# A change to a kernel

A Trainium2 kernel in Tile. Each change is traced through the code before it is run; then its result is given, and at the end why.

## The inputs

From the reference program:

~~~python
D_MODEL = 1024
BATCH = 1
SEQ = 512
DEPTH = 2
CHUNK = 64
MEM_LEN = 256
Q_BLOCK = 128
RMS_EPS = 1e-6
NEG_INF = -1e30
FOX_HEAD_DIM = 64
FOX_HEADS = (D_MODEL // 2) // FOX_HEAD_DIM
DIFF_QK_DIM = 64
DIFF_V_DIM = 2 * DIFF_QK_DIM
DIFF_HEADS = (D_MODEL // 2) // DIFF_V_DIM
ATTN_IN_WIDTH = 3 * FOX_HEADS * FOX_HEAD_DIM + FOX_HEADS + DIFF_HEADS * (4 * DIFF_QK_DIM + DIFF_V_DIM)
MLSTM_HEADS = 4
MLSTM_V_DIM = D_MODEL // MLSTM_HEADS
MLSTM_QK_DIM = MLSTM_V_DIM // 2
MLSTM_CONV = 4
MLSTM_IN_WIDTH = 2 * MLSTM_HEADS * MLSTM_QK_DIM + 2 * MLSTM_HEADS * MLSTM_V_DIM + 2 * MLSTM_HEADS
XATTN_HEADS = 4
XATTN_HEAD_DIM = D_MODEL // XATTN_HEADS
D_FF = 256 * math.ceil(8 * D_MODEL / 3 / 256)
FFN_CONV = 3
N_EVEN = (DEPTH + 1) // 2
N_ODD = DEPTH // 2
kernel_name = "fox_diff_mlstm_convffn_hybrid"
~~~

The reference program's inputs, by name, type and shape:

~~~text
x: float32 [1, 512, 1024]
mem: float32 [1, 256, 1024]
mix_norm: float32 [2, 1024]
xattn_norm: float32 [2, 1024]
mem_norm: float32 [2, 1024]
ffn_norm: float32 [2, 1024]
attn_w_in: float32 [1, 1024, 3080]
attn_fox_bf: float32 [1, 8]
diff_lq1: float32 [1, 64]
diff_lk1: float32 [1, 64]
diff_lq2: float32 [1, 64]
diff_lk2: float32 [1, 64]
diff_subln: float32 [1, 128]
attn_w_out: float32 [1, 1024, 1024]
mlstm_w_in: float32 [1, 1024, 3080]
mlstm_conv_qk: float32 [1, 4, 1024]
mlstm_b_i: float32 [1, 4]
mlstm_b_f: float32 [1, 4]
mlstm_head_norm: float32 [1, 1024]
mlstm_w_out: float32 [1, 1024, 1024]
xattn_wq: float32 [2, 1024, 1024]
xattn_wkv: float32 [2, 1024, 2048]
xattn_wo: float32 [2, 1024, 1024]
ffn_w_up: float32 [2, 1024, 5632]
ffn_conv_w: float32 [2, 3, 5632]
ffn_conv_b: float32 [2, 5632]
ffn_w_down: float32 [2, 2816, 1024]
final_norm: float32 [1024]
~~~

## The kernel

This version passes the check below. Parts that the changes do not touch are left out, as marked.

~~~python
import math
import numpy as np
import concourse.bass as bass
import concourse.tile as tile
from concourse import mybir
from concourse.masks import make_identity
F32 = mybir.dt.float32
F32R = mybir.dt.float32r
I32 = mybir.dt.int32
AF = mybir.ActivationFunctionType
ALU = mybir.AluOpType
AX = mybir.AxisListType
P = 128
SEQ = 512
DM = 1024
KB8 = DM // P
MEM = 256
DFF = 2816
NPAIR = DFF // P
CHUNKS = [(0, 4), (4, 4), (8, 4), (12, 4), (16, 6)]
SEVEN = (4, 5, 6, 7, 8, 9, 10, 11, 12, 13, 14, 15, 16, 17, 18, 19, 20, 21)
# ... lines 22 to 28 stand in the diff
BIG = 1e30
OFF = 16
BANKS = {"s": ("s", 2), "b": ("s", 2), "w": ("w", 2), "t": ("w", 2)}
FOX_Q, FOX_K, FOX_V, FOX_F, DIF_Q, DIF_K, DIF_V = 0, 512, 1024, 1536, 1544, 2056, 2568
VEC = {}
_at = 0
for _name, _n in (
    ("mix", 16), ("xat", 16), ("mem", 16), ("ffn", 16), ("fin", 8),
    ("cw", 2 * 3 * 44), ("cb", 2 * 44), ("mcw", 4 * 8), ("hn", 8), ("sub", 1),
    ("foxb", 1), ("bi", 1), ("bf", 1), ("lam", 256),
):
    VEC[_name] = (_at, _n)
    _at += _n
NVEC = _at
class Item:
    def __init__(self, fn, dur, deps, prio, take, free, chain, pre, after, order, load, st):
        self.fn, self.dur, self.deps, self.prio, self.st = fn, dur, list(deps), prio, st
        self.take, self.free, self.chain, self.pre, self.after = take, free, chain, pre, after
        self.order, self.load = [o for o in order if o is not None], load
        self.ready = None
class Plan:
    def __init__(self, prev=None, hold=(), **res):
        self.items = []
        self.t = prev.t if prev else 0.0
        self.eng = dict(prev.eng) if prev else {"A": 0.0, "D": 0.0, "G": 0.0}
        self.res = {k: [0.0] * n for k, n in res.items()}
        self.banks = {b: 0.0 for b in range(4) if b not in hold}
        self.res["acc"] = self.banks.values()
    def add(self, fn, dur=0.0, deps=(), prio=None, take=(), free=(), chain=(), pre=(), after=0.0, order=(), load=(), st=None):
        it = Item(fn, dur, [d for d in deps if d is not None], len(self.items) if prio is None else prio, take, free, chain, pre, after, order, load, st)
        it.n = len(self.items)
        self.items.append(it)
        return it
    def run(self):
        todo = sorted(self.items, key=lambda i: (i.prio, i.n))
        eng, t = self.eng, self.t
        while todo:
            soon, pick = float("inf"), None
            held = set()
            for i in todo:
                if any(d.ready is None for d in i.deps + i.order) or held & set(i.take):
                    continue
                held |= set(i.take)
                if any(len(self.res[r]) < i.take.count(r) for r in i.take):
                    continue
                at = max([i.after] + [d.ready for d in i.deps] + [sorted(self.res[r])[i.take.count(r) - 1] for r in i.take])
                if at <= t:
                    pick = i
                    break
                soon = min(soon, at)
            if pick is None:
                assert soon < float("inf"), [(i.n, i.prio, i.take) for i in todo[:10]]
                t = soon
                continue
            todo.remove(pick)
            for r in pick.take:
                if r == "acc":
                    b = min(self.banks, key=self.banks.get)
                    del self.banks[b]
                    pick.st.setdefault("banks", []).append(b)
                else:
                    self.res[r].remove(min(self.res[r]))
            for e, d in pick.pre:
                eng[e] = max(eng[e], t - 4.0) + d
            t += pick.dur
            u = t + (0.1 if pick.chain else 0.0)
            for e, d in pick.chain:
                u = max(u, eng[e]) + d
                eng[e] = u
                u += 0.06
            for e, d in pick.load:
                eng[e] = max(eng[e], t) + d
            pick.ready = u
            pick.fn()
            for r in pick.free:
                if r == "acc":
                    self.banks[pick.st["banks"].pop(0)] = u
                else:
# ... lines 107 to 113 stand in the diff
        self.deps = [d for d in deps if d is not None]
        self.take, self.free = take, free
        self.end = None
        self.narrow, self.block = False, None
class Sched:
    def __init__(self, **res):
        self.tasks = []
        self.slots = {r: [0.0] * n for r, n in res.items()}
        self.turn = {r: 0 for r in res}
    def add(self, eng, dur, fn, deps, prio, take=(), free=(), lat=0.25):
        t = Task(eng, dur, fn, deps, prio, take, free, lat)
        t.n = len(self.tasks)
        self.tasks.append(t)
        return t
    def slot(self, r):
        s = self.slots[r]
        if r == "acc":
            return min(range(len(s)), key=lambda i: s[i])
        return self.turn[r] % len(s)
    def run(self):
        order = sorted(self.tasks, key=lambda t: (t.prio, t.n))
        todo = {}
        want = {r: [] for r in self.slots}
        for t in order:
            todo.setdefault(t.eng, []).append(t)
        for t in self.tasks:
            for r, _ in t.take:
                want[r].append(t)
        now = {e: 0.0 for e in todo}
        inf = float("inf")
        idle = 0.0
        done = []
        while any(todo.values()):
            best = None
            for e, ts in todo.items():
                soon, pick = inf, None
                for t in ts[:120]:
                    at = 0.0 if e == "-" else now[e]
                    ok = True
                    for d in t.deps:
                        if d.end is None:
                            ok = False
                            break
                        at = max(at, d.end + (0.0 if d.eng == e else d.lat))
                    if not ok:
                        continue
                    for r, _ in t.take:
                        if want[r][0] is not t:
                            ok = False
                            break
                        at = max(at, self.slots[r][self.slot(r)])
                    if not ok or at == inf:
                        continue
                    if at < soon - 1e-6:
                        soon, pick = at, t
                if pick is not None and (best is None or soon < best[0]):
                    best = (soon, e, pick)
            assert best is not None, [(e, t.n, t.prio, [d.n for d in t.deps if d.end is None], t.take) for e, ts in todo.items() for t in ts[:3]]
            at, e, t = best
            todo[e].remove(t)
            if e == "PE":
                idle += at - now[e]
            t.start, t.end = at, at + t.dur
            now[e] = t.end
            for r, st in t.take:
                want[r].pop(0)
                s = self.slot(r)
                self.turn[r] += 1
                self.slots[r][s] = inf
                st["_" + r] = s
            for r, st in t.free:
                self.slots[r][st["_" + r]] = t.end + 0.1
            done.append(t)
# ... lines 187 to 191 left out
        for t in done:
            if t.fn:
                t.fn()
class Builder:
# ... lines 196 to 206 left out
    def til(self, pool, tag, shape=(P, 512), dtype=F32, bufs=None):
        return pool.tile(list(shape), dtype, tag=tag, name=self.nm(tag), bufs=bufs or 2)
# ... lines 209 to 243 left out
    def p_proj(self, pl, src, xs, evac, chain, deps=(), kdeps=None, edeps=(), prio=None, n=SEQ, nk=KB8, order=None, etake=(), per=2, eorder=(), load=(), off=0):
        order = order or list(range(nk))
        st = {}
        last = None
        cuts = list(range(0, nk, per)) + ([nk - 1] if per == 2 and nk > 6 else [])
        for c, e in zip(cuts, cuts[1:] + [nk]):
            ks = order[c:e]
            def fn(c=c, ks=ks):
                if c == 0:
                    st["w"] = self.weight(src, nk * P, off)
                    st["ps"] = self.acc_bank(st["banks"][0])
                (wh, wl), (xh, xl) = st["w"], xs()
                for j, k in enumerate(ks):
                    s = slice(k * P, (k + 1) * P)
                    self.mm3(st["ps"][:, :n], wh[:, s], wl[:, s], xh[k][:, :n], xl[k][:, :n], c + j == 0, c + j == nk - 1)
            d = list(deps) if c == 0 else [last]
# ... lines 260 to 262 left out
            last = pl.add(
                fn, 3 * len(ks) * MM * n / 512, d, prio, take=("acc", "wt") if first else (), free=("wt",) if e == nk else (),
                pre=(("A", 0.12 * nk), ("D", 0.14 * nk)) if first else (), st=st,
            )
        return pl.add(lambda: evac(st["ps"]), 0, [last, *edeps], prio, take=etake, free=("acc",), chain=chain, order=eorder, load=load, st=st)
    def p_proj_tok(self, pl, src, xs, ntok, evac, deps=(), kdeps=None, edeps=(), prio=None, n=512, etake=(), ready=None):
# ... lines 269 to 271 left out
        for k in range(KB8):
            def fn(k=k):
                c, k2 = divmod(k, per)
                if k2 == 0:
                    st["w"] = ready if ready and c == 0 else self.weight(src[c], off=0 if n == 512 else 48)
                if k == 0:
                    st["ps"] = [self.acc_bank(b) for b in st["banks"]]
                (wh, wl), (xh, xl) = st["w"], xs()
                mm = self.nc.tensor.matmul
                ws = slice(k2 * n, (k2 + 1) * n)
                for t in range(ntok):
                    ps = st["ps"][t][:, :n]
                    ts = slice(t * P, (t + 1) * P)
                    mm(ps, xh[k][:, ts], wh[:, ws], start=(k == 0), stop=False)
                    mm(ps, xh[k][:, ts], wl[:, ws], start=False, stop=False)
                    mm(ps, xl[k][:, ts], wh[:, ws], start=False, stop=(k == 7))
            first = k % per == 0
            last = pl.add(
                fn, 3 * ntok * MM * n / 512, [*deps, last, *(kdeps or {}).get(k, [])], prio,
                take=(("acc",) * ntok if k == 0 else ()) + (("wt",) if first else ()),
                free=("wt",) if k % per == per - 1 else (), pre=(("A", 0.95), ("D", 1.14)) if first else (), st=st,
            )
        return [
            pl.add(
                lambda t=t: evac(t, st["ps"][t][:, :n]), 0, [last, *edeps], prio, take=etake if t == 0 else (), free=("acc",),
                chain=(("A", 0.1 + 0.4 * n / 512), ("D", 0.07 + 0.6 * n / 512)), st=st,
# ... lines 298 to 300 left out
    def p_norm(self, pl, state, n, done, scale, eps, fin, deps=(), prio=None, after=0.0, fdeps=(), chain=(("A", 0.5),)):
# ... lines 302 to 306 left out
        a = pl.add(one, 0.4 * n / 512, deps, prio, take=("s",), free=("s",), chain=(("D", 2.3),), after=after)
        return pl.add(two, 0.5 * n / 512, [a, *fdeps], prio, take=("s",), free=("s",), chain=chain)
    def x_norm(self, pl, prio=0, after=0.0, deps=()):
        def fin(r, rb):
            self.r, self.rb = r, rb
        return self.p_norm(pl, self.state, SEQ, (self.sp, "rb", 1), 1.0 / DM, EPS, fin, deps, prio, after)
    def xs(self):
        return self.xh, self.xl
    def p_out(self, pl, src, mixed, kdeps, gain, gi, order, prio, reload=False, order0=None):
        state = {}
        done = []
        for m in range(KB8):
            e = self.p_proj(
                pl, src[m], mixed, lambda ps, m=m: self.xadd(m, ps, reload), (("D", 0.6),), kdeps=kdeps, order=order, prio=prio + m
            )
            done.append(
                pl.add(lambda m=m: self.xprep(m, gain, gi, state), 0, [e], prio + m, chain=(("A", 0.52), ("D", 0.66), ("A", 0.52)), order=[order0])
# ... lines 324 to 389 left out
    def first_squares(self, k, st):
# ... lines 391 to 395 left out
        if k in (1, 4):
            st["t"] = self.til(self.mp, "pt", (P, 1536), bufs=3)
# ... lines 398 to 464 left out
    def p_gate(self, pl, weights, w, evac, kdeps=None, edeps=(), prio=0):
        st = {}
        last = None
        for k in range(KB8):
            def fn(k=k):
                if k == 0:
                    st["g"] = weights()
                    st["ps"] = self.bank("w")
                mm = self.nc.tensor.matmul
                mm(st["ps"][:w, :], st["g"][:, k, :], self.xh[k][:], start=(k == 0), stop=False)
                mm(st["ps"][:w, :], st["g"][:, k, :], self.xl[k][:], start=False, stop=(k == 7))
            last = pl.add(fn, 2 * MM, [last, *(kdeps or {}).get(k, [])], prio, take=("w",) if k == 0 else ())
        return pl.add(lambda: evac(st["ps"]), 0, [last, *edeps], prio, free=("w",), chain=(("A", 0.5), ("D", 0.6), ("D", 0.6), ("D", 0.4)))
# ... lines 478 to 496 left out
        nc.vector.tensor_tensor(out=l, in0=l, in1=e, op=ALU.add)
        nc.vector.scalar_tensor_tensor(out=z, in0=z, scalar=0.0, in1=l, op0=ALU.min, op1=ALU.subtract)
        f = g(tc)
        nc.vector.tensor_tensor_scan(out=f, data0=self.ones[:h, 0:1].to_broadcast([h, SEQ]), data1=z, initial=0.0, op0=ALU.mult, op1=ALU.add)
        return f
    def split_rows(self, pool, *rows):
        t = pool.tile([P, SEQ], F32R, name=self.nm("rows"))
        self.nc.gpsimd.memset(t[:].bitcast(F32), 0.0)
        for n, v in enumerate(rows):
            h = v.shape[0]
            hi, lo = t[64 * n : 64 * n + h, :], t[64 * n + 32 : 64 * n + 32 + h, :]
            self.nc.scalar.copy(hi, v)
            part = self.til(self.sp, "sqt")
            self.nc.scalar.copy(part[:h, :], hi.bitcast(F32))
            self.nc.vector.tensor_tensor(out=lo, in0=v, in1=part[:h, :], op=ALU.subtract)
        return t
    def bcast_row(self, rows, c):
        ps = self.bank("b")
        s = self.til(self.sp, "sel", (P, P), F32R)
        self.nc.vector.tensor_copy(s[:], self.selc[:, c : c + 1].to_broadcast([P, P]))
        self.nc.tensor.matmul(ps[:], s[:], rows[:], start=True, stop=True)
        return ps
    def q_parts(self, ps):
        nc, mp = self.nc, self.mp
        tq = self.til(mp, "tmp")
        nc.vector.scalar_tensor_tensor(out=tq[:], in0=ps[:], scalar=-0.125, in1=self.rb[:], op0=ALU.mult, op1=ALU.mult)
        out = []
        for s in range(2):
            a, b = slice(64 * s, 64 * s + 64), slice(64 - 64 * s, 128 - 64 * s)
            qa = self.til(mp, f"qa{s}", dtype=F32R, bufs=2)
            nc.scalar.copy(qa[a, :], tq[a, :])
            self.sub(qa[b, :], tq[a, :], qa[a, :])
            out.append(qa)
        return out
    def k_parts(self, ps, par):
        nc, mp = self.nc, self.mp
        tk = self.til(mp, "tmp")
        nc.vector.tensor_tensor(out=tk[:], in0=ps[:], in1=self.rb[:], op=ALU.mult)
        out = []
        for s in range(2):
            a, b = slice(64 * s, 64 * s + 64), slice(64 - 64 * s, 128 - 64 * s)
            ka = self.til(mp, f"ka{s}", dtype=F32R, bufs=2)
            kb = self.kbt[s][par]
            nc.scalar.copy(ka[a, :], tk[a, :])
            nc.scalar.copy(ka[b, :], tk[a, :])
            self.sub(kb[a, :], tk[a, :], ka[a, :])
            out.append((ka, kb))
        return out
    def p_qk(self, pl, dq, dk, par, kdeps, edeps, prio):
        st = {}
        q = self.p_proj(
            pl, dq, self.xs, lambda ps: st.update(q=self.q_parts(ps)), (("D", 0.66), ("A", 0.52), ("D", 0.6), ("D", 0.6)), load=(("A", 0.52),),
            kdeps=kdeps, edeps=edeps, prio=prio, etake=("qk",),
        )
        k = self.p_proj(
            pl, dk, self.xs, lambda ps: st.update(k=self.k_parts(ps, par)), (("D", 0.6), ("A", 0.52), ("D", 0.6), ("D", 0.6)), load=(("A", 1.56),),
            kdeps=kdeps, edeps=edeps, prio=prio, eorder=[q],
        )
        return st, [q, k]
    def p_soft(self, pl, st, s, i, bias, deps, prio):
        nc, mp = self.nc, self.mp
        n = P * (i + 1)
        nn = max(n, 256)
        res = {}
        def score():
            qa, (ka, kb) = st["q"][s], st["k"][s]
            ps = self.bank("s")
            b = bias()
            qs = qa[:, i * P : (i + 1) * P]
            nc.tensor.matmul(ps[:, :nn], qs, ka[:, :nn], start=True, stop=False)
            nc.tensor.matmul(ps[:, :nn], qs, kb[:, :nn], start=False, stop=True)
            e = res["e"] = self.x[self.turns % 8]
            self.turns += 1
            sm = res["sm"] = self.til(self.sp, "sm", (P, 4), bufs=12)
            nc.vector.tensor_tensor_reduce(
                out=e[:, :n], in0=ps[:, :n], in1=b, scale=1.0, scalar=3.0e38, op0=ALU.add, op1=ALU.min, accum_out=sm[:, 0:1]
            )
        def expo():
            e, sm = res["e"], res["sm"]
            nc.scalar.activation(e[:, :n], e[:, :n], AF.Exp, scale=-1.0, bias=sm[:, 0:1], accum_out=sm[:, 1:2])
            nc.vector.reciprocal(out=sm[:, 2:3], in_=sm[:, 1:2])
        a = pl.add(score, 2 * MM * nn / 512, deps, prio, take=("s", "e"), free=("s",), chain=(("D", 0.07 + 0.54 * n / 512),))
        b = pl.add(expo, 0, [a], prio, chain=(("A", 0.3 + 0.4 * n / 512), ("D", 0.08)))
        return res, a, b
    def p_turn(self, pl, res, i, pt, deps, prio):
        n = (i + 1) / 4
        return pl.add(
            lambda: self.turn(res["e"], i, pt["t"]), 0.43 * n, deps, prio, take=("w",), free=("w", "e"), chain=(("A", 0.1 + 0.4 * n),) if i % 2 else (("D", 0.07 + 0.54 * n),)
        )
    def turn(self, e, i, pt):
        nc = self.nc
        ps = self.bank("t")
        for j in range(i + 1):
            nc.tensor.transpose(ps[:, j * P : (j + 1) * P], e[:, j * P : (j + 1) * P], self.ident[:])
        n = min(i + 1, 3)
        copy = nc.scalar.copy if i % 2 else nc.vector.tensor_copy
        copy(pt[:].rearrange("p (a b) -> p a b", b=512)[:, :n, i * P : (i + 1) * P], ps[:, : n * P].rearrange("p (a b) -> p a b", b=P))
        if i == 3:
            nc.vector.tensor_copy(pt[:, 1024:1152], ps[:, 384:512])
    def weigh(self, v, cols, pt):
        ps = self.bank("w")
        for j in range(4):
            at = 1024 if j == 3 else 640 * j
            self.nc.tensor.matmul(ps[:, j * P : 512], v[j][:, cols], pt[:, at : at + 512 - j * P], start=(j == 0), stop=(j == 3))
        return ps
    def p_values(self, pl, src, n, edeps, prio, kdeps=None, ready=None):
        out = [None] * 4
        def evac(t, ps):
            out[t] = self.til(self.mp, "v", bufs=8)
            self.nc.scalar.activation(out[t][:, :n], ps, AF.Identity, scale=self.r[:, t : t + 1])
        return out, self.p_proj_tok(pl, src, self.xs, 4, evac, edeps=edeps, prio=prio, kdeps=kdeps, n=n, etake=("v",), ready=ready)
    def lam(self):
        nc = self.nc
        a0 = VEC["lam"][0]
        lp = self.til(self.mp, "tmp")[:, :P].rearrange("p (a b) -> p a b", a=2)
        lv = self.vec[:, a0 : a0 + 256].rearrange("p (a b c) -> p a b c", a=2, b=2)
        nc.vector.tensor_tensor(out=lp, in0=lv[:, :, 0, :], in1=lv[:, :, 1, :], op=ALU.mult)
        le = self.til(self.sp, "le", (P, 2), bufs=1)
        nc.vector.tensor_reduce(out=le[:], in_=lp, axis=AX.X, op=ALU.add)
        ly = self.til(self.sp, "ly", (P, 2), bufs=1)
        ln = self.til(self.sp, "ln", (P, 2), bufs=1)
        nc.scalar.activation(ly[:], le[:], AF.Exp)
        nc.scalar.activation(ln[:], ly[:], AF.Ln)
        nc.vector.tensor_tensor(out=ln[:], in0=le[:], in1=ln[:], op=ALU.subtract)
        nc.vector.tensor_scalar(out=ln[:], in0=ln[:], scalar1=1e-4, scalar2=-1e-4, op0=ALU.min, op1=ALU.max)
        nc.vector.scalar_tensor_tensor(out=le[:], in0=ln[:], scalar=1.0, in1=ly[:], op0=ALU.add, op1=ALU.mult)
        self.nlam = self.til(self.sp, "nlam", (P, 1), bufs=1)
        nc.vector.tensor_scalar(out=self.nlam[:], in0=le[:, 1:2], scalar1=le[:, 0:1], scalar2=-0.2, op0=ALU.subtract, op1=ALU.add)
    def mix0(self):
        nc, t, tc = self.nc, self.t, self.tc
        with tc.tile_pool(name="mix0", bufs=1, reuse_waits="tile") as mp:
            self.mp = mp
            self.kbt = [[mp.tile([P, 512], F32R, name=f"kb{s}{i}") for i in range(2)] for s in range(2)]
            for s in range(2):
                for i in range(2):
                    nc.vector.memset(self.kbt[s][i][64 - 64 * s : 128 - 64 * s, :].bitcast(F32), 0.0)
            NTA = 3
            sub8 = self.warm[:, 2:3]
            dmask = mp.tile([P, 512], F32, name="dmask")
            nc.vector.memset(dmask[:], 0.0)
            nc.vector.memset(dmask[0:64, 448:512], BIG)
            mh, ml = ([None if k in (2, 3) else mp.tile([P, SEQ], F32R, name=f"{n}{k}") for k in range(8)] for n in ("mh", "ml"))
            pl = Plan(s=2, w=2, e=8, qk=2, pt=3, ta=NTA, v=2, wt=3)
            self.state = {}
            self.turns = 0
            self.xh, self.xl = [None] * 8, [None] * 8
            self.x = [self.xp.tile([P, SEQ], F32, name=f"x{k}") for k in range(KB8)]
            gw = self.gate_weights(t["gate0"], 8, [(0, 0, 40, 8)])
            vw = self.weight_tiles()
            halves = [slice(0, 512), slice(512, 1024)]
            for k in range(KB8):
                nc.sync.dma_start(self.x[k][:], t["x"][k])
                if k < 2:
                    nc.sync.dma_start(vw[0][:, halves[k]], t["dv"][0][:, halves[k]])
                if k == 4:
                    self.load_vec()
            xk, sq, last, vd, sums = {}, {}, None, [], []
            for k in range(KB8):
                def gained(k=k):
                    self.xh[k] = self.til(self.xp, f"xh{k}", dtype=F32R, bufs=1)
                    self.xl[k] = self.til(self.xp, f"xl{k}", dtype=F32R, bufs=1)
                    if k == 0:
                        nc.vector.tensor_copy(vw[1][:, halves[0]], vw[0][:, halves[0]])
                    self.gained(k, self.x[k][:], self.col("mix", k), self.xh[k][:], self.xl[k][:])
                at = X_AT + X_STEP * (k + min(k, 2))
                xk[k] = [pl.add(gained, 0, (), 0, chain=(("A", 0.61), ("D", 0.66)), after=at)]
                c = (("A", 0.52), ("D", 0.6)) if k else (("A", 0.52),)
                last = pl.add(lambda k=k: self.first_squares(k, sq), 0, (), 0, chain=c, after=at, order=[last])
                sums.append(last)
                if k < 2:
                    def part(k=k):
                        if k:
                            nc.scalar.copy(vw[1][:, halves[k]], vw[0][:, halves[k]])
                        self.sub(vw[2][:, halves[k]], vw[0][:, halves[k]], vw[1][:, halves[k]])
                    vd.append(pl.add(part, 0, (), 0, chain=(("A", 0.5), ("D", 0.6)), after=at + X_STEP))
            for k in range(2):
                xk[k].append(vd[k])
            last = pl.add(lambda: self.first_sums(sq), 0.86, sums, 0.5, take=("s",))
            def inverse():
                self.r = self.root(sq["ps"], 4)
            def spread():
                self.rb = self.bcast_cols(self.r, SEQ, self.sp, "rb", 1)
            norm = pl.add(inverse, 0, [last], 0.5, free=("s",), chain=(("A", 0.3), ("D", 1.2)))
            norm = pl.add(spread, 0.5, [norm], 0.5, take=("s",), free=("s",), chain=(("A", 0.5),))
            rows = {}
            def gates(ps):
                z = rows["z"] = self.til(self.memp, "mem", bufs=8)[:8, :]
                self.gate_rows(z, ps, 0, 32, 8, "foxb")
                self.lam()
                nc.vector.tensor_scalar(out=sub8, in0=self.col("sub"), scalar1=0.8, scalar2=None, op0=ALU.mult)
            def decays():
                f = self.log_sigmoid_sum(rows["z"], 8, mp, "ta", "tb", "tmp", NTA)
                rows["f"] = self.split_rows(mp, f)
            g = self.p_gate(pl, lambda: gw, 40, gates, xk, [norm], 1)
            g = pl.add(decays, 0, [g], 1, take=("ta", "ta"), free=("ta", "ta"), chain=(("A", 1.0), ("D", 4.0), ("A", 1.0), ("D", 0.6)), after=DECAY_AT)
            kd = {}
            used = []
            for h in range(4):
                p = 10 + 10 * h
                if h == 0:
                    v, ve = self.p_values(pl, t["dv"], 512, [norm], p - 1, xk, vw[1:])
                    used = []
                st, qk = self.p_qk(pl, t["dq"][h], t["dk"][h], h % 2, xk, [norm], p)
                pt = {}
                got = pl.add(lambda pt=pt: pt.update(t=self.til(mp, "pt", (P, 1536), bufs=3)), 0, qk, p + SOFT_PRIO, take=("pt",))
                ss, ts = [], []
                for i in range(4):
                    n = P * (i + 1)
                    bias = lambda n=n: dmask[:, 512 - n : 512]
                    r1, a1, b1 = self.p_soft(pl, st, 0, i, bias, qk, p + SOFT_PRIO)
                    r2, a2, b2 = self.p_soft(pl, st, 1, i, bias, qk, p + SOFT_PRIO)
                    def both(r1=r1, r2=r2, n=n):
                        e1, s1, e2, s2 = r1["e"], r1["sm"], r2["e"], r2["sm"]
                        nc.vector.tensor_tensor(out=s2[:, 3:4], in0=s2[:, 2:3], in1=self.nlam[:], op=ALU.mult)
                        nc.scalar.activation(e2[:, :n], e2[:, :n], AF.Copy, scale=s2[:, 3:4])
                        nc.vector.scalar_tensor_tensor(out=e1[:, :n], in0=e1[:, :n], scalar=s1[:, 2:3], in1=e2[:, :n], op0=ALU.mult, op1=ALU.add)
                    c = pl.add(both, 0, [b1, b2], p + SOFT_PRIO, free=("e",), chain=(("D", 0.08), ("A", 0.1 + 0.45 * n / 512), ("D", 0.07 + 0.6 * n / 512)))
                    ss += [a1, a2]
                    ts.append(self.p_turn(pl, r1, i, pt, [c, got], p + SOFT_PRIO))
                pl.add(lambda: None, 0, ss, p + SOFT_PRIO, free=("qk",))
                sq, o = {}, {}
                def weigh(h=h, pt=pt, sq=sq, o=o, v=v):
                    ps = self.weigh(v, slice(h * P, h * P + P), pt["t"])
                    o["o"] = self.til(mp, "ta", bufs=NTA)
                    sq["sq"] = self.til(mp, "tb")
                    nc.scalar.copy(o["o"][:], ps[:])
                    nc.scalar.activation(sq["sq"][:], o["o"][:], AF.Square)
                w = pl.add(weigh, 2.14, ts + ve, p + SOFT_PRIO, take=("w", "ta"), free=("w", "pt"), chain=(("A", 0.5),))
                used.append(w)
                if h == 3:
                    pl.add(lambda: None, 0, used, p + SOFT_PRIO, free=("v",))
                w = pl.add(lambda: None, 0, [w], p + SOFT_PRIO, chain=(("A", 0.52),))
                def scaled(r, rb, h=h, o=o):
                    q = o["o"]
                    nc.vector.scalar_tensor_tensor(out=q[:], in0=q[:], scalar=sub8, in1=rb[:], op0=ALU.mult, op1=ALU.mult)
                    self.split(mh[4 + h][:], ml[4 + h][:], q[:])
                f = self.p_norm(pl, sq, SEQ, (), 1.0 / P, EPS, scaled, [w], p + SOFT_PRIO, chain=(("D", 0.66),))
                kd[4 + h] = [pl.add(lambda: None, 0, [f], p + SOFT_PRIO, free=("ta",), chain=(("A", 0.52), ("D", 0.6)))]
            for p_ in range(4):
                p = 50 + 10 * p_
                if p_ % 2 == 0:
                    v, ve = self.p_values(pl, t["fv"][p_ // 2], 256, [norm], p - 1, xk)
                    used = []
                st, qk = self.p_qk(pl, t["fq"][p_], t["fk"][p_], p_ % 2, xk, [norm], p)
                ss = []
                kd[p_] = []
                items = []
                for s in range(2):
                    h = 2 * p_ + s
                    pt = {}
                    fb = {}
                    def spread(h=h, fb=fb):
                        fps = self.bcast_row(rows["f"], h)
                        fb["b"] = self.til(mp, "ta", bufs=NTA)
                        nc.scalar.copy(fb["b"][:], fps[:])
                    b = pl.add(spread, MM, [g, *qk], p + SOFT_PRIO, take=("s", "ta"), free=("s",), chain=(("A", 0.5),))
                    got = pl.add(lambda pt=pt: pt.update(t=self.til(mp, "pt", (P, 1536), bufs=3)), 0, qk, p + SOFT_PRIO, take=("pt",))
                    items.append((h, s, pt, fb, b, got, []))
                for i in range(4):
                    n = P * (i + 1)
                    for h, s, pt, fb, b, got, ts in items:
                        def bias(i=i, n=n, fb=fb):
                            fm = self.til(mp, "tb")
                            nc.gpsimd.affine_select(
                                out=fm[:, :n], in_=fb["b"][:, :n], pattern=[[-1, n]], compare_op=ALU.is_ge, fill=BIG, base=i * P, channel_multiplier=1
                            )
                            return fm[:, :n]
                        r1, a1, b1 = self.p_soft(pl, st, s, i, bias, qk + [b], p + SOFT_PRIO)
                        def norm1(r1=r1, n=n):
                            e, sm = r1["e"], r1["sm"]
                            nc.vector.tensor_scalar(out=e[:, :n], in0=e[:, :n], scalar1=sm[:, 2:3], scalar2=None, op0=ALU.mult)
                        c = pl.add(norm1, 0, [b1], p + SOFT_PRIO, chain=(("D", 0.13 + 0.27 * n / 512),))
                        ss.append(a1)
                        ts.append(self.p_turn(pl, r1, i, pt, [c, got], p + SOFT_PRIO))
                pl.add(lambda: None, 0, ss, p + SOFT_PRIO, free=("qk", "ta", "ta"))
                def weigh(p_=p_, pts=[i[2] for i in items], v=v):
                    ps = self.bank("w")
                    for j in range(4):
                        at = 1024 if j == 3 else 640 * j
                        for s in range(2):
                            c = p_ % 2 * P + 64 * s
                            nc.tensor.matmul(
                                ps[64 * s : 64 * s + 64, j * P : 512], v[j][:, c : c + 64], pts[s]["t"][:, at : at + 512 - j * P],
                                start=(j == 0), stop=(j == 3), tile_position=(0, 64 * s),
                            )
                    if mh[p_] is None:
# ... lines 783 to 785 left out
                kd[p_].append(
                    pl.add(weigh, 2.4, ts + ve, p + SOFT_PRIO, take=("w",), free=("w", "pt", "pt"), chain=(("A", 0.5), ("D", 0.6)))
# ... lines 788 to 796 left out
    def p_memory(self, pl, layer, at, step, order=()):
# ... lines 798 to 809 left out
        for k in range(KB8):
            def prep(k=k):
                both = self.til(mp, "mem", (P, 2, MEM), F32R, bufs=8)
                self.mem.append((both[:, 0, :], both[:, 1, :]))
# ... lines 814 to 817 left out
            done[k] = [pl.add(prep, 0, (), 0, after=at + step * (k // 4) + (k % 4) * 0.7, order=[last], chain=(("A", 0.71), ("D", 0.4)), load=(("D", 0.4),))]
# ... lines 819 to 825 left out
    def p_fill(self, pl, layer, after, prio, blocks):
        self.fills = []
        for b in range(blocks):
            st = {}
            last = None
            for m in (2 * b, 2 * b + 1):
                for k in range(0, KB8, 4):
                    def fn(m=m, k=k, st=st):
                        if k == 0:
                            st["w"] = self.weight(self.t["xk"][layer, m], off=OFF)
                            if m % 2 == 0:
                                st["ps"] = self.acc_bank(st["banks"][0])
                        (wh, wl), (xh, xl) = st["w"], self.mems()
                        ps = st["ps"][:, m % 2 * MEM : m % 2 * MEM + MEM]
                        for j in range(k, k + 4):
                            s = slice(j * P, (j + 1) * P)
                            self.mm3(ps, wh[:, s], wl[:, s], xh[j], xl[j], j == 0, j == 7)
                    first = k == 0
                    last = pl.add(
                        fn, 6 * MM, [*(self.memdone[7] if first else ()), last], prio, after=after,
                        take=("wt",) + (("acc",) if m % 2 == 0 else ()) if first else (), free=() if first else ("wt",),
                        pre=(("A", 0.95), ("D", 1.14)) if first else (), st=st,
                    )
            self.fills.append(st)
    def xattn(self, layer):
        nc, t, tc = self.nc, self.t, self.tc
        with tc.tile_pool(name=f"xa{layer}", bufs=1, reuse_waits="tile") as mp:
            self.mp = mp
            pl = Plan(self.plan, [st["banks"][0] for st in self.fills], s=2, w=2, e=4, q=2, pt=2, wt=3)
# ... lines 855 to 860 left out
            norm = self.x_norm(pl, 0, deps=self.xdone[7])
# ... lines 862 to 864 left out
            for h in range(4):
                p = 10 + 10 * h
                ke = []
                for m in (2 * h, 2 * h + 1):
# ... lines 869 to 872 left out
                    kc = (("D", 0.34), ("A", 0.34), ("D", 0.34))
                    if m < 2 * len(self.fills):
                        st = self.fills[m // 2]
                        ke.append(
# ... lines 877 to 882 left out
                    ke.append(
# ... lines 884 to 889 left out
                for d in range(2):
# ... lines 891 to 895 left out
                    qe.append(
                        self.p_proj(
                            pl, t["xq"][layer, 2 * h + d], self.xs, query, (("D", 0.66), ("A", 0.52), ("D", 0.6)), kdeps=self.xdone, edeps=[norm], prio=p, eorder=list(qe),
# ... lines 899 to 910 left out
                got = pl.add(ptget, 0, qe, p + 5, take=("pt",))
                ss, ts = [], []
                for i in range(4):
                    res = {}
                    sl = slice(i * P, (i + 1) * P)
                    def score(h=h, qs=qs, res=res, sl=sl):
# ... lines 917 to 920 left out
                        e = res["e"] = self.til(mp, "xe", (P, MEM), bufs=4)
                        sm = res["sm"] = self.til(self.sp, "sm", (P, 4), bufs=12)
                        nc.vector.tensor_reduce(out=sm[:, 0:1], in_=sp[:, :MEM], axis=AX.X, op=ALU.max, negate=True)
                        nc.scalar.activation(e[:], sp[:, :MEM], AF.Exp, bias=sm[:, 0:1], accum_out=sm[:, 1:2])
                    def scaled(res=res):
                        e, sm = res["e"], res["sm"]
                        nc.vector.reciprocal(out=sm[:, 2:3], in_=sm[:, 1:2])
                        nc.vector.tensor_scalar(out=e[:], in0=e[:], scalar1=sm[:, 2:3], scalar2=None, op0=ALU.mult)
                    def turn(res=res, sl=sl, pts=pts):
                        tp = self.bank("t")
                        for j in range(2):
                            nc.tensor.transpose(tp[:, j * P : (j + 1) * P], res["e"][:, j * P : (j + 1) * P], self.ident[:])
                        self.split(pts["h"][:, :, sl], pts["l"][:, :, sl], tp[:, :MEM].rearrange("p (a b) -> p a b", b=P))
                    a = pl.add(score, 3 * MM, ke + qe, p + 5, take=("s", "e"), free=("s",), chain=(("D", 0.35), ("A", 0.5)))
                    b = pl.add(scaled, 0, [a], p + 5, chain=(("D", 0.35),))
                    ss.append(a)
                    ts.append(pl.add(turn, 0.22, [b, got], p + 5, take=("w",), free=("w", "e"), chain=(("A", 0.3), ("D", 0.35))))
                pl.add(lambda: None, 0, ss, p + 5, free=("q",))
                ws = []
                for d in range(2):
# ... lines 941 to 948 left out
                    ws.append(pl.add(weigh, 6 * MM, ts + ve, p + 5, take=("w",), free=("w",), chain=(("A", 0.5), ("D", 0.6))))
                    kd[2 * h + d] = [ws[-1]]
                pl.add(lambda: None, 0, ws, p + 5, free=("pt",))
# ... lines 952 to 957 left out
    def ffn_steps(self, layer, mp):
# ... lines 959 to 969 left out
        def pe(dur, fn, deps, take=(), free=()):
            clock[0] += dur
            return add("PE", dur, fn, deps, clock[0] - dur, take, free, 0.2)
        def joined(deps, prio, free):
            return add("-", 0.0, None, deps, prio, (), free, 0.0)
# ... lines 975 to 979 left out
        def load(st, tag, src, cols, at):
            def fn():
                to = raw_tile(st, tag)[:, :cols]
                nc.sync.dma_start(to.rearrange("p (a b) -> p a b", a=2) if len(src.shape) == 3 else to, src)
            return add("SP", 0.0017 * cols, fn, (), at, [(tag, st)], (), 4.0)
# ... lines 985 to 1003 left out
        def block(src, nk, xs, at, bank, deps, steps, tag="raw", off=0):
# ... lines 1005 to 1007 left out
            for c in range(steps):
                def fn(c=c):
                    if c == 0:
                        st["ps"] = self.acc_bank(st["_acc"]) if bank == "acc" else self.bank(bank)
                    for k in range(c * per, (c + 1) * per):
                        self.mm3(st["ps"][:], *st["rows"](k), *xs(k), k == 0, k == nk - 1)
                last = pe(0.7 * per, fn, [lo, last, *deps], [(bank, st)] if c == 0 else (), [("h", st)] if c == steps - 1 else ())
# ... lines 1015 to 1045 left out
        def forms(k, at):
# ... lines 1047 to 1062 left out
            formed.append(add("DVE", tt(1024), lambda: self.sub(tl[k][:], st["r"], th[k][:]), [h], at, (), [("sa", st)]))
        def tail(p, st, deps, at):
# ... lines 1065 to 1078 left out
            for j in range(2):
                a = add("ACT", ACV, lambda j=j: conv(j), deps[j] + last[:1], at + 2.0, [("c", st)] if j == 0 else ())
                for n in (1, 0):
                    a = add("DVE", STT, lambda j=j, n=n: tap(j, n), [a], at + 4.0)
                last.append(a)
# ... lines 1084 to 1093 left out
        def rows(st, at):
            def fn():
                st["hs_"] = hs2[st["_hs"]]
            return add("-", 0.0, fn, (), at, [("hs", st)])
        def plain(p, fill):
# ... lines 1099 to 1102 left out
            for j in range(2):
# ... lines 1104 to 1110 left out
                ready.append([add("DVE", 0.6, evac, [last, get, normed], clock[0] + 2.0, (), [("acc", b)])])
                fill()
            tail(p, st, ready, clock[0] + 3.0)
        def seven(p, fill):
            st, sa, sb, r2, f1, f3, s2, s4, a22 = ({} for _ in range(9))
# ... lines 1116 to 1119 left out
            def onto(out, src, cols, deps, due):
                return add("POOL", 0.0029 * cols, lambda: nc.gpsimd.dma_start(out(), src(), accum_op=ALU.add), deps, due, (), (), 6.0)
# ... lines 1122 to 1124 left out
            l2 = load(r2, "raw", A1, 1024, at - 12.0)
# ... lines 1126 to 1128 left out
            def split(s, cols, deps, due, alloc, take, raw, free=()):
# ... lines 1130 to 1132 left out
                h = add("ACT", act(cols), hi, deps, due - 3.0, take)
                return add("DVE", tt(cols), lambda: self.sub(s["wl"][:, :cols], raw(), s["wh"][:, :cols]), [h], due - 2.0, (), free)
            def s2_():
                tt_(out=raw_tile(sb, "sb")[:], in0=sa["sa"][:, 512:], in1=r2["raw"][:, :512], op=ALU.add)
            b2 = add("DVE", tt(512), s2_, [b1, l2], at - 5.0, [("sb", sb)])
            w3 = split(f3, 1024, [l2], at, lambda: parts(f3, OFF), [("h", f3)], lambda: r2["raw"][:])
            w2 = split(s2, 512, [b2], at, lambda: small(s2, "s2"), [("s2", s2)], SB)
            w1 = split(f1, 1024, [b1], at + 1.0, lambda: parts(f1, OFF), [("h", f1)], lambda: sa["sa"][:])
            b4 = add("DVE", tt(512), lambda: tt_(out=SB(), in0=SB(), in1=r2["raw"][:, 512:], op=ALU.add), [w2], at - 1.5)
# ... lines 1142 to 1144 left out
            joined([w3, b2, b4], at, [("raw", r2)])
# ... lines 1146 to 1211 left out
        def fill():
            nonlocal queue
            if queue:
                down(*queue.pop(0))
# ... lines 1216 to 1235 left out
        if layer == 1:
            self.finish(mp, *(list(p) for p in zip(*(acts[p] for p in range(16, 22)))))
            return
        self.state = state
    def mix1(self):
        nc, t, tc = self.nc, self.t, self.tc
        H = 4
        with tc.tile_pool(name="mix1", bufs=1, reuse_waits="tile") as mp:
# ... lines 1244 to 1267 left out
            g = pl.add(lambda: None, 0, [g], 1, chain=(("A", 1.0), ("D", 7.0)))
            uc = pl.add(ucols, 0.4, [g], 2, take=("s",), free=("s",), chain=(("D", 0.1),))
            v = [[None] * 4, [None] * 4]
            ves = []
            for nh in range(2):
# ... lines 1273 to 1275 left out
                ves.append(self.p_proj_tok(pl, t["mv"][nh], self.xs, 4, values, edeps=[norm], prio=2 if nh == 0 else V1_PRIO))
# ... lines 1277 to 1293 left out
            cc = (("D", 0.6), ("A", 0.52), ("D", 1.98), ("A", 0.52), ("D", 0.66), ("A", 0.52))
            for h in range(H):
# ... lines 1296 to 1302 left out
                for d in range(2):
# ... lines 1304 to 1308 left out
                    oe.append(self.p_proj(pl, t["mog"][2 * h + d], self.xs, gate, (("D", 0.6), ("A", 0.52), ("D", 0.34)), edeps=[norm], prio=p + OGATE_PRIO))
# ... lines 1310 to 1317 left out
                b1 = pl.add(most, MM, [uc, qe], p, take=("s",), free=("s",), chain=(("A", 0.5),))
                b2 = pl.add(emts, MM, [uc, qe], p + 1, take=("s",), free=("s",), chain=(("A", 0.5),))
                got = pl.add(lambda: None, 0, [qe, ke], p + 1, take=("at",))
                ss, xs_ = [], []
                for s in range(4):
# ... lines 1323 to 1336 left out
                    a = pl.add(score, 4 * MM * n / 512, [qe, ke, b1, got], p + 1, take=("s",), free=("s",), chain=(("D", 0.07 + 0.54 * n / 512),))
                    ss.append(a)
                    xs_.append(a)
# ... lines 1340 to 1346 left out
                se = pl.add(sums, 0, xs_, p + 1, chain=(("D", 1.3),))
# ... lines 1348 to 1357 left out
                de = pl.add(dens, 0.86, [se, b2], p + 1, take=("w",), free=("w",), chain=(("A", 0.5),))
                ns = []
                for d in range(2):
# ... lines 1361 to 1373 left out
                    a = pl.add(nums, 2.14, xs_ + ves[h // 2] + [de], p + 1, take=("w",), free=("w",) + (("at",) if d else ()), chain=(("A", 0.5),))
                    ns.append(pl.add(lambda: None, 0, [a], p + 1, chain=(("A", 0.52), ("D", 0.6))))
# ... lines 1376 to 1390 left out
                f = self.p_norm(pl, st, SEQ, (), 1.0 / 256, 0.0, scaled, ns, p + 3, fdeps=oe, chain=(("D", 1.32),))
                for d in range(2):
                    f = pl.add(lambda: None, 0, [f], p + 3, chain=(("D", 0.6), ("A", 0.52), ("D", 0.6)))
# ... lines 1394 to 1399 left out
    def finish(self, mp, ah, al):
# ... lines 1401 to 1423 left out
        def write(ps, t, f, r, vector):
            out = outs.pop(0)
# ... lines 1426 to 1444 left out
        def norm(c):
            r.append(self.rsqrt_last(sq[:, c], 256))
# ... lines 1447 to 1549 left out
~~~

## The check

Each version is built for the chip and then run in the instruction-level simulator with its race detector on. The run must end, and the outputs must be finite and agree with the reference within bounds. A version can fail by a data race, a semaphore race, a deadlock, NaN or inf, wrong values, a read of memory that it has not written, or a refusal by the build. The simulator fills memory that was never written with NaN and refuses most reads of bytes that still belong to an earlier tile. Tile gives a tile its slot at its first write; tiles of one tag take their slots in the order in which the code first writes them, while other ready work may be reordered; a deadlock over slots is found when the kernel is built.

## Change 1, to the kernel above

~~~diff
--- before.py
+++ after.py
@@ -22,7 +22,7 @@
 EPS = 1e-6
 X_AT, X_STEP = 2.6, 0.6
 WARM = 12
-DECAY_AT = 90.0
+DECAY_AT = 95.0
 MEM_AT, MEM_STEP = (140.0, 90.0), (24.0, 16.0)
 FILLS, FILL_AT, FILL_PRIO = 2, (210.0, 140.0), 99
 SOFT_PRIO, OGATE_PRIO, V1_PRIO = 5, 18, 31
@@ -107,7 +107,7 @@
                     self.res[r].append(u)
         self.t = t
         return t
-MM = 0.216
+MM = 0.2275
 class Task:
     def __init__(self, eng, dur, fn, deps, prio, take, free, lat):
         self.eng, self.dur, self.fn, self.prio, self.lat = eng, dur, fn, prio, lat
~~~

### Trace

1. The diff, in order.
 - Hunk 1 sets `DECAY_AT` from 90.0 to 95.0. It is the `after=` of the `decays` item in mix0, which touches resource `ta`, tags `ta`/`tb`/`tmp`, the `mem` tile in `rows["z"]` and the rows tile.
 - Hunk 2 sets `MM` from 0.216 to 0.2275. It is the assumed time of one 512-column matmul in `Plan` durations, so it touches only the order in which closures are traced, hence the picks of `self.banks`, `self.x[self.turns % 8]` and tag rotation.
 - No operand, shape, size or engine changes. The space total is unaltered apart from which slot serves which tile.

2. Can the planner stall on `DECAY_AT`? In `run`, once the deps of `decays` are ready, `held |= set(i.take)` reserves `ta`, and `at = max([i.after] ...)` gives 95. If nothing else is ready, `soon` is finite and `t = soon`. Until then the head 0 `weigh`, with `take=("w", "ta")`, is skipped by `held & set(i.take)` before it adds `w` to `held`, so transposes can still take `w`. At t=95 `decays` takes two of `NTA = 3`, runs, and returns both. The assertion is not reached this way.

3. Does the delay exhaust `pt`? With `pt=3`, heads 0, 1 and 2 can hold one each while `weigh` 0 is delayed. Head 3 then waits in `got`. At 95 `decays` releases `ta`, `weigh` 0 runs and frees `pt`. Projection time grows by 0.2275/0.216 = 1.053, and 90 × 1.053 = 94.8, so the new 95 keeps nearly the old position relative to PE work.

4. Can `self.x[self.turns % 8]` be overwritten early? This is the sharpest question, as `e` only counts eight slots. A differential head makes eight scores: turns 0, 2, 4, 6 are `r1` and 1, 3, 5, 7 are `r2`. `both` frees one count for `r2`, and `p_turn` frees `r1`. The next head's score 0 wants x[0], whose reader is turn 0 of the previous head. That turn depends on `both`, becomes ready at the instant the count returns, and has the lower priority number, so it goes first unless `w` or `pt` is missing.

5. The missing-`pt` case is head 3 before 95. Its turns wait while its `both` items return four counts. The next user is fox pair 0, whose scores depend on `qk + [b]`, and `b` is `spread` with `take=("s", "ta")`. `ta` is reserved by `decays` until 95, and `b` also depends on `g`, which is `decays` itself. After 95, `weigh` 0 at priority 15 outranks `spread` at 55 for `ta` and frees the `pt` that head 3 needs. The fox scores therefore follow, with head 3's turns at 45 ahead of them.

6. Fox pairs: two `pt` per pair of three. Pair 1's second head may wait for pair 0's `weigh`, while its first head's turns return counts. A score that would reuse the wrong row belongs to pair 2, which needs pair 2 projections, two `ta` and `qk`. Pair 0's `weigh` has priority 55 and needs its own turns, the values in `ve` and a `w`, so it likely comes well before. The 5% stretch lengthens the projections between, which widens this gap.

7. `kbt[s][par]` is rewritten two heads later. Scores of one head hold `s` and `e` in priority order, `free=("qk",)` follows all of them, and `qk=2` bounds the pairs. That limit does not depend on `MM`.

8. Tag `mem`, eight slots: `z` is the first tile, read by `decays` at 95. `p_memory` prepares its tiles from `MEM_AT` 140 on and behind `order=[g]`, where `g` is `decays`, so the eighth prepared tile finds z's reader already traced.

9. Fills: `take` of `acc` at `FILL_PRIO` 99, kept for xattn as `hold`. Could they starve `p_values`, which takes four banks at once? Its items for pairs 2 and 3 have priority 69 and reserve `acc` through `held` once ready, so they precede the fills even if mix0 runs slower past 210. The fills leave two banks in either order.

10. Rotation in `xe` (4) and `sm` (12): the first is bounded by `e=4`, the second is live until `both` or `norm1`, with at most eight scores open. Several mix1 and FFN bodies are left out and cannot be checked. Cross-engine order is derived by Tile from the traced accesses, so a different trace order brings no unguarded access.

11. Weighing: most printed limits are a count, a priority or a dependency, not a time; an exception is the modulo choice of `self.x`. That is the riskiest access, closed by `take=("s", "e")` together with turn priority and the `g` dependency of `spread`. Forecast: the version is expected to pass, with remaining risk in a slot-order deadlock or an early overwrite in schedules that hand tracing cannot reproduce.

Verdict before the run: it passes the check (chance of passing: 84 in 100).

### Result

The version produced NaN or inf.

~~~text
NonfiniteError: dt.float32@ta_233_1248_set:[[512, 128], [1, 512]]_acted has 8192 nonfinite elements, 12.5%
~~~

## Trying a fix

The message belongs to a diff head's `weigh`: 8192 of 128 × 512 elements are 64 queries over 128 partitions. `dmask[0:64, 448:512]` puts `BIG` in exactly 64 rows of a block. A raw diff score turned into `pt` gives about 1e30 in tag `ta`, and `AF.Square` overflows. So a live `e` was overwritten. `both` returns the count of an odd row, yet `self.x[self.turns % 8]` names the next even row, whose `p_turn` may still be waiting for a later time of `w`. `run` then picks the next head's score, which needs only `s` and `e`. Step 4 named this case but dismissed it. The new `MM` and `DECAY_AT` move this order; the message does not separate them. The repair must hand out the very row that was released, keeping both timings. Other printed tags rotate through `til`.

~~~diff
--- before.py
+++ after.py
@@ -566,6 +566,5 @@
             nc.tensor.matmul(ps[:, :nn], qs, ka[:, :nn], start=True, stop=False)
             nc.tensor.matmul(ps[:, :nn], qs, kb[:, :nn], start=False, stop=True)
-            e = res["e"] = self.x[self.turns % 8]
-            self.turns += 1
+            e = res["e"] = self.turns.pop(0)
             sm = res["sm"] = self.til(self.sp, "sm", (P, 4), bufs=12)
             nc.vector.tensor_tensor_reduce(
@@ -581,6 +580,9 @@
     def p_turn(self, pl, res, i, pt, deps, prio):
         n = (i + 1) / 4
+        def turned():
+            self.turn(res["e"], i, pt["t"])
+            self.turns.append(res["e"])
         return pl.add(
-            lambda: self.turn(res["e"], i, pt["t"]), 0.43 * n, deps, prio, take=("w",), free=("w", "e"), chain=(("A", 0.1 + 0.4 * n),) if i % 2 else (("D", 0.07 + 0.54 * n),)
+            turned, 0.43 * n, deps, prio, take=("w",), free=("w", "e"), chain=(("A", 0.1 + 0.4 * n),) if i % 2 else (("D", 0.07 + 0.54 * n),)
         )
     def turn(self, e, i, pt):
@@ -639,7 +641,7 @@
             pl = Plan(s=2, w=2, e=8, qk=2, pt=3, ta=NTA, v=2, wt=3)
             self.state = {}
-            self.turns = 0
             self.xh, self.xl = [None] * 8, [None] * 8
             self.x = [self.xp.tile([P, SEQ], F32, name=f"x{k}") for k in range(KB8)]
+            self.turns = list(self.x)
             gw = self.gate_weights(t["gate0"], 8, [(0, 0, 40, 8)])
             vw = self.weight_tiles()
@@ -711,4 +713,5 @@
                         nc.scalar.activation(e2[:, :n], e2[:, :n], AF.Copy, scale=s2[:, 3:4])
                         nc.vector.scalar_tensor_tensor(out=e1[:, :n], in0=e1[:, :n], scalar=s1[:, 2:3], in1=e2[:, :n], op0=ALU.mult, op1=ALU.add)
+                        self.turns.append(e2)
                     c = pl.add(both, 0, [b1, b2], p + SOFT_PRIO, free=("e",), chain=(("D", 0.08), ("A", 0.1 + 0.45 * n / 512), ("D", 0.07 + 0.6 * n / 512)))
                     ss += [a1, a2]
~~~

Each closure now removes or returns a row in the same item that takes or frees `e`, so the list length equals the count and no live row is reused. The last reader is always traced before the next write, which Tile orders. No tile or space is added, and planner decisions stay the same. The remaining risk is a hidden slot-order fault elsewhere, or a left-out use of `self.turns` as a number; both look small. Chance of passing: 87 in 100.

The patched version passed the check.

The pass confirms that handing out released rows ends the nonfinite values; it shows neither which head collided nor which constant tipped the order, and it was not run on a chip. The patch cures the fault. It keeps both timings, and the planner's counts and durations stay. "Other printed tags rotate through `til`" misses `self.kbt[s][par]`: fixed tiles picked by parity beside `qk=2`, which are safe only while `qk` is returned in head order.

## Why change 1 failed

The code decides the rule: `take=("s", "e")` counts free buffers but names none, so a buffer picked by rotation is safe only where that very buffer has been released by the time it is picked, as it is when releases come in rotation order. Before the change only the order that its times produced protected these lines. A chip would be harmed: Tile orders accesses as traced, and here the traced order itself destroys live data (not run).

The trace in hindsight. Step 4 found the right access and then closed it with "so it goes first unless `w` or `pt` is missing". Step 5 followed only `pt`; nobody followed `w`. An item whose `at` exceeds `t` reserves only its own `take`, so a turn waiting for `w` does not hold back a score that takes `s` and `e`.

Step 11 listed the modulo choice as an exception and still called it closed by `take=("s", "e")`. Its "turn priority" is no guard for the reason above. Step 6's reliance on priorities and a "gap" for the fox pairs is an argument from modelled time, not an order, so it proves no safety either. The `g` dependency of `spread` only holds the fox scores until `decays` has run; it does not order one differential head against the next. Step 5's last sentence is unsupported too: after `decays`, only priorities put head 3's turns before the fox scores, and no dependency does. The patched version needs none of these arguments for the rows of `self.x`.

To carry over. When a change alters modelled times or start times in this planner, check that each buffer picked by rotation has itself been released when it is picked; where releases can come out of order, a count and a priority alone do not protect it.
